# A change to a kernel

A Trainium2 kernel in raw Bass. Each change is traced through the code before it is run; then its result is given, and at the end why.

## The inputs

From the reference program:

~~~python
D_MODEL = 1024
BATCH = 1
SEQ = 256
DEPTH = 4
N_MIXERS = 3
N_A = (DEPTH + 2) // 3
N_B = (DEPTH + 1) // 3
N_C = DEPTH // 3
BLOCK = 128
N_META = 16
PAD = BLOCK - N_META
NEG = -1e30
DEEPNORM_ALPHA = (2.0 * DEPTH) ** 0.25
DEEPNORM_BETA = (8.0 * DEPTH) ** -0.25
LN_EPS = 1e-5
RMS_EPS = 1e-6
FOX_HEADS = 16
FOX_HEAD_DIM = 64
FOX_GATE_BIAS = 4.0
SWA_Q_HEADS = 16
SWA_KV_HEADS = 2
SWA_HEAD_DIM = 64
WINDOW = 128
ROPE_THETA = 500000.0
ROPE_DIM = SWA_HEAD_DIM // 4
MLA_HEADS = 16
MLA_Q_LORA = 384
MLA_KV_LORA = 256
MLA_NOPE = 64
MLA_ROPE = 32
MLA_V = 64
MLA_ROPE_THETA = 10000.0
D_FF = 2816
CONV_W = 3
kernel_name = "hybrid_fox_swa_mla_convffn_trunk"
~~~

The reference program's inputs, by name, type and shape:

~~~text
x: float32 [1, 256, 1024]
meta_tokens: float32 [16, 1024]
ln1_g: float32 [4, 1024]
ln1_b: float32 [4, 1024]
ln2_g: float32 [4, 1024]
ln2_b: float32 [4, 1024]
fox_w_in: float32 [2, 1024, 3088]
fox_b_f: float32 [2, 16]
fox_w_o: float32 [2, 1024, 1024]
swa_w_in: float32 [1, 1024, 1280]
swa_sinks: float32 [1, 16]
swa_w_o: float32 [1, 1024, 1024]
mla_w_a: float32 [1, 1024, 672]
mla_g_q: float32 [1, 384]
mla_g_kv: float32 [1, 256]
mla_w_uq: float32 [1, 384, 1536]
mla_w_ukv: float32 [1, 256, 2048]
mla_w_o: float32 [1, 1024, 1024]
ffn_w_in: float32 [4, 1024, 5632]
ffn_conv_w: float32 [4, 3, 5632]
ffn_conv_b: float32 [4, 5632]
ffn_w_out: float32 [4, 2816, 1024]
~~~

## The kernel

This version passes the check below. Parts that the changes do not touch are left out, as marked.

~~~python
from contextlib import ExitStack
import numpy as np
import concourse.bass as bass
from concourse import mybir
F32 = mybir.dt.float32
F32R = mybir.dt.float32r
ALU = mybir.AluOpType
ACT = mybir.ActivationFunctionType
P = 128
D = 1024
DC = D // P
SEQ = 256
N_META = 16
T = SEQ + N_META
DEPTH = 4
ALPHA = (2.0 * DEPTH) ** 0.25
LN_EPS = 1e-5
RMS_EPS = 1e-6
NEG = -1e30
HEADS = 16
HD = 64
ROPE_DIM = HD // 4
WINDOW = 128
Q_LORA, KV_LORA, MLA_ROPE = 384, 256, 32
D_FF = 2816
FC = D_FF // P
FA = 13
SPLIT = (FA + 1) // 2
# ... lines 29 to 41 stand in the diff
PCOL = (0, P, 3 * P)
PW = PCOL[2] + T
TAIL = T - 2 * P
PT1, PT2, PTW = T, T + P + TAIL, T + P + 2 * TAIL
KINDS = tuple(("fox", "swa", "mla")[i % 3] for i in range(DEPTH))
K_ROWS = {"fox": HD + 1, "swa": HD, "mla": HD + MLA_ROPE}
SCALE = {"fox": HD ** -0.5, "swa": HD ** -0.5, "mla": (HD + MLA_ROPE) ** -0.5}
class Stage:
    def __init__(self, name, panels, units, body=None, banks=BANKS, shift=0):
        self.name, self.panels, self.units, self.banks, self.shift = name, panels, units, banks, shift
        self.body = body or len(panels)
        self.turns = len(panels) // self.body
        self.body_units = units // self.turns
    def new_units(self, j):
        before = {u for p in self.panels[:j] for u, _, _ in p}
        return sorted({u for u, _, _ in self.panels[j]} - before)
def whole(name, n, body=None, banks=BANKS, shift=0):
    return Stage(name, [[(j, k, k) for k in range(DC)] for j in range(n)], n, body, banks, shift)
# ... lines 60 to 62 left out
def latent_pairs(name):
# ... lines 64 to 66 left out
    return Stage(name, [[(u, t, k) for t, k in p] for u, g in enumerate(groups) for p in g], PAIRS + 2, banks=2)
# ... lines 68 to 72 left out
def down(name):
    one = [(u, t, sum(DOWN_TILES[:u]) + t) for u in range(3) for t in range(DOWN_TILES[u])]
    return Stage(name, [[(3 * j + u, t, k) for u, t, k in one] for j in range(DC)], 3 * DC, 4)
MIXER = {
    "fox": [whole("v", 8, 4), whole("qk", 16, banks=2), whole("o", 8, 4)],
    "swa": [whole("vk", 2), whole("q", 8, banks=2), whole("o", 8, 4, shift=2)],
    "mla": [whole("a", 6), latent_pairs("qkv"), whole("o", 8, 4)],
}
FFN = [whole("up", 2 * FC, 4), down("down")]
def plan():
    u = p = 0
    layers = []
    for kind in KINDS:
        stages = {}
        for s in MIXER[kind] + FFN:
            stages[s.name] = (s, u, p)
            u += s.units
            p += len(s.panels)
        layers.append(stages)
    return layers, u, p
LAYERS, N_UNITS, _ = plan()
# ... lines 94 to 100 stand in the diff
    for name, width in (
        ("ident", P), ("ones", P), ("perm_swa", P), ("perm_mla", P),
        ("mask_causal", SW), ("mask_window", SW),
        ("cos_swa", T), ("sin_swa", T), ("cos_mla", T), ("sin_mla", T),
        ("ln", DEPTH * 2 * 2 * DC), ("conv", DEPTH * 2 * FC * 4), ("sinks", HEADS),
        ("gate_b", 2), ("gate_w", 2 * DC * 16), ("rms_g", 5), ("pick", HEADS),
    ):
        at[name] = (n, n + width)
# ... lines 109 to 115 stand in the diff
            return ctx.enter_context(nc.sbuf_tensor(name, shape, dt))
        def sem(name):
            return ctx.enter_context(nc.semaphore(name))
        h_all = sb("h", [P, DC + 2, T])
        h, squares = h_all[:, 0:DC], h_all[:, DC:DC + 2]
        h_hi = sb("h_hi", [P, DC, ROW], F32R)[:, :, 0:T]
        h_lo = sb("h_lo", [P, DC, ROW], F32R)[:, :, 0:T]
        hid_hi = sb("hid_hi", [P, FA, ROW], F32R)[:, :, 0:T]
        hid_lo = sb("hid_lo", [P, FA, ROW], F32R)[:, :, 0:T]
        with nc.sbuf_tensor("keys", [P, HEADS, T], F32) as keys:
            pass
        hid2 = sb("hid2", [P, 2, FC - FA, ROW], F32R)[:, :, :, 0:T]
        queries = sb("queries", [P, HEADS, T])
        q_rope = sb("q_rope", [P, 4, T])
        v_tok = sb("v_tok", [P, 3, D])
        raw = [sb(f"raw{s}", [P, UNIT]) for s in range(RING)]
        w_hi = [sb(f"w_hi{s}", [P, UNIT], F32R) for s in range(RING)]
        w_lo = [sb(f"w_lo{s}", [P, UNIT], F32R) for s in range(RING)]
        cst = sb("cst", [P, N_CONST])
        pick = sb("pick", [P, HEADS], F32R)
        dec = sb("dec", [P, SW], F32R)
        scores = sb("scores", [P, 2, SW])
        probs = sb("probs", [P, 4, PW])
        probs_t = sb("probs_t", [P, 2, PTW])
        stats = sb("stats", [P, 2, 2, 3])
        neg_sinks = sb("neg_sinks", [P, HEADS])
        sink_exp = sb("sink_exp", [P, 2, 3])
        rinv = sb("rinv", [P, 2, 3])
# ... lines 144 to 156 stand in the diff
        gate_w = c("gate_w").rearrange("p (n k m) -> p n k m", n=2, k=DC)
        x_view = x.rearrange("k p t -> p k t")
        raw_landed = [sem(f"raw_landed{s}") for s in range(RING)]
        x_landed = [sem(f"x_landed{n}") for n in range(X_PARTS)]
        const_landed, out_stored = sem("const_landed"), sem("out_stored")
# ... lines 162 to 169 stand in the diff
        taken, scored, masked = sem("taken"), sem("scored"), sem("masked")
        exped, normed, transposed = sem("exped"), sem("normed"), sem("transposed")
        pt_copied, mixed = sem("pt_copied"), sem("mixed")
        o_hi, o_split = sem("o_hi"), sem("o_split")
        v_turned, v_copied = sem("v_turned"), sem("v_copied")
        gate_done, gate_act, decay_done = sem("gate_done"), sem("gate_act"), sem("decay_done")
        swapped, roped, rope_key = sem("swapped"), sem("roped"), sem("rope_key")
        key_roped = sem("key_roped")
        lat_sq, lat_sum, lat_std, lat_hi = (
            sem(n) for n in ("lat_sq", "lat_sum", "lat_std", "lat_hi"))
        conv_begun, silu_done, gate_mul, hid_hi_done, hid_ready = (
            sem(n) for n in ("conv_begun", "silu_done", "gate_mul", "hid_hi_done", "hid_ready"))
        dve_own, act_own, pool_own = sem("dve_own"), sem("act_own"), sem("pool_own")
        class Own:
# ... lines 184 to 195 left out
            def link(self, ins):
                ins.then_inc(self.s, 1)
                self.k += 1
                value = self.i * self.per + (self.off + self.k) if self.looping else self.base + self.k
                self.eng.wait_ge(self.s, value)
        def bank(p, n=BANKS):
            return ps[:, p % n, 0:T]
# ... lines 203 to 220 left out
        def _(sp):
            sp.dma_start(raw[0][:], weights[0]).then_inc(raw_landed[0], 16)
# ... lines 223 to 225 left out
            for u in range(1, RING):
                sp.dma_start(raw[u][:], weights[u]).then_inc(raw_landed[u], 16)
            sp.dma_start(cst[:], consts).then_inc(const_landed, 16)
            def unit(u, s):
                sp.wait_ge(lo_ready, u - (RING - 1))
                src = weights[u] if isinstance(u, int) else weights[bass.ds(u, 1)].rearrange("a p n -> p (a n)")
                sp.dma_start(raw[s][:], src).then_inc(raw_landed[s], 16)
# ... lines 233 to 243 left out
        def _(pe):
            def panel(s, u0, p0, i, j, rhs, ready, t0):
                pn = i * s.body + (p0 + j)
                b = bank(p0 + j + s.shift, s.banks)[:, t0:T]
                if not (isinstance(pn, int) and pn < s.banks):
                    pe.wait_ge(bank_free, pn - (s.banks - 1))
                tiles = s.panels[j]
                new = set(s.new_units(j))
                for n, (u, t, k) in enumerate(tiles):
                    un = i * s.body_units + (u0 + u)
                    first = u in new
                    if first:
                        pe.wait_ge(lo_ready, un + 1)
# ... lines 257 to 259 left out
                    slot = (u0 + u) % RING
                    whi, wlo = w_hi[slot][:, t * P:(t + 1) * P], w_lo[slot][:, t * P:(t + 1) * P]
                    xhi, xlo = (x_part[:, t0:T] for x_part in rhs(k))
                    m = pe.matmul(b, whi, xhi, start=n == 0, stop=False)
                    if first and not (isinstance(un, int) and un == 0):
                        m.then_inc(w_used, 1)
                    pe.matmul(b, whi, xlo, start=False, stop=False)
                    m = pe.matmul(b, wlo, xhi, start=False, stop=n == len(tiles) - 1)
                m.then_inc(panel_done, 1)
            def leading_panels(s, u0, p0, rhs, ready, count, t0, ks=range(DC)):
                for k in ks:
                    ready(k)
                    for j in range(count):
                        b, slot = bank(p0 + j + s.shift)[:, t0:T], (u0 + j) % RING
                        if k == 0:
                            if p0 + j >= BANKS:
                                pe.wait_ge(bank_free, p0 if s.shift else p0 + j - (BANKS - 1))
                            pe.wait_ge(lo_ready, u0 + j + 1)
                        whi, wlo = w_hi[slot][:, k * P:(k + 1) * P], w_lo[slot][:, k * P:(k + 1) * P]
                        xhi, xlo = (x_part[:, t0:T] for x_part in rhs(k))
                        m = pe.matmul(b, whi, xhi, start=k == 0, stop=False)
                        if (k == 0 and j == 0 and u0) or (k == DC - 1 and j):
                            m.then_inc(w_used, 1)
                        pe.matmul(b, whi, xlo, start=False, stop=False)
# ... lines 284 to 297 stand in the diff
                            after(i, j)
                if straight:
                    for i in range(s.turns):
                        turn(i)
                elif lead:
                    turn(0)
                    turns(pe, s.turns, turn, first=1)
                else:
                    turns(pe, s.turns, turn)
            def from_h(k):
                return h_hi[:, k, :], h_lo[:, k, :]
            def from_first(k):
# ... lines 310 to 314 left out
            def norm_ready(n):
                return lambda k: pe.wait_ge(h_ready, 8 * n + k + 1)
            n_v = [0]
            def turn_value(m, where):
                b = ps[:, where]
                for ch in (2, 0, 1):
                    a, e = ch * P, min(T, (ch + 1) * P)
                    t = pe.transpose(b[0:e - a, ch * P:(ch + 1) * P], v_t(m)[:, a:e], ident)
                t.then_inc(v_turned, 1)
            def score(a, kind, hn):
# ... lines 325 to 328 left out
                for ch, (lo, hi) in enumerate(CHUNKS):
                    m = pe.matmul(ps[0:hi - lo, 2 + s, SCOL[ch]:SCOL[ch + 1]], q[:, lo:hi], key[:, 0:hi],
                                  start=True, stop=True)
                m.then_inc(scored, 1)
            def score_pair(a, kind, m):
# ... lines 334 to 341 left out
                for ch, (lo, hi) in enumerate(CHUNKS):
                    hi_q = max(hi, P)
                    for s in range(2):
                        r = HD * s
                        ins = pe.matmul(ps[0:hi_q - lo, 2 + s, SCOL[ch]:SCOL[ch + 1]],
                                        queries[r:r + HD, m, lo:hi_q], keys[r:r + HD, m if fox else m // 4, 0:hi],
                                        start=not fox, stop=not fox or ch == 2)
                ins.then_inc(scored, 2)
            def turn(a, hn):
# ... lines 351 to 354 left out
                b, pr = ps[:, 4 + hn % 2], probs[:, hn % 4]
                def one(col, ch, key, keys_n=P):
                    q = CHUNKS[ch][1] - CHUNKS[ch][0]
                    c0 = PCOL[ch] + key
                    return pe.transpose(b[0:keys_n, col:col + q], pr[0:q, c0:c0 + keys_n], ident[0:q, 0:q])
                one(PT1 + TAIL - P, 1, P)
                one(PTW - P, 2, 2 * P, TAIL)
                one(0, 0, 0)
                one(N_META, 1, 0)
                one(N_META + P, 2, 0)
                one(PT1 + TAIL, 2, P).then_inc(transposed, 1)
            def mix(a, kind, m):
                pe.wait_ge(pt_copied, HEADS * a + 2 * m + 2)
                pe.wait_ge(o_split, PAIRS * a + m)
                for n, (t, lo, c0) in enumerate(((0, 0, 0), (1, P, PT1), (2, 2 * P, PT2))):
                    for s in range(2):
                        hn = 2 * m + s
                        col = (hn // 8 if kind == "swa" else hn) * HD
                        ins = pe.matmul(ps[HD * s:HD * s + HD, 6, lo:T], v_tok[:, t, col:col + HD],
                                        probs_t[:, s, c0:c0 + T - lo], start=n == 0, stop=n == 2)
                ins.then_inc(mixed, 1)
# ... lines 376 to 388 stand in the diff
                    with pe.Fori(0, WARM // 4):
                        for _ in range(4):
                            pe.matmul(ps[:, 7, 0:T], w_hi[slot][:, 0:P], w_hi[slot][:, P:P + T], start=True, stop=True)
            def o_ready(a, kind, k):
                if k == 0:
                    pe.wait_ge(bank_free, LAYERS[a]["o"][2])
                if k == O_LED:
                    turn(a, HEADS - 2)
                    turn(a, HEADS - 1)
                if k == DC - 1:
                    mix(a, kind, PAIRS - 1)
                pe.wait_ge(o_split, PAIRS * a + k + 1)
            def lead_o(a, kind, ks):
                s, u0, p0 = LAYERS[a]["o"]
                t0 = LAST_FROM["o"] if a == DEPTH - 1 else 0
                leading_panels(s, u0, p0, from_first, lambda k: o_ready(a, kind, k), O_LEAD, t0, ks)
            n_swap = [0]
            n_fox = 0
            for a, kind in enumerate(KINDS):
                nr = norm_ready(2 * a)
                if kind == "fox":
                    pv, (sq, uq, pq) = LAYERS[a]["v"][2], LAYERS[a]["qk"]
                    def value(m):
                        pe.wait_ge(bank_free, pv + m + 1)
# ... lines 413 to 433 left out
                    for m in range(PAIRS + 1):
                        if m == 1:
                            pe.wait_ge(decay_done, n_fox + 1)
                        if m:
                            pe.wait_ge(taken, PAIRS * n_fox + m)
                            pe.wait_ge(bank_free, pq + 2 * m)
# ... lines 440 to 462 left out
                elif kind == "swa":
# ... lines 464 to 468 left out
                    def swap(src, done, where=7):
                        pe.wait_ge(bank_free, done)
                        if n_swap[0] >= first_swap + 2:
                            pe.wait_ge(roped, n_swap[0])
                        pe.matmul(ps[:, where, 0:T], perm, src, start=True, stop=True).then_inc(swapped, 1)
# ... lines 474 to 498 left out
                else:
# ... lines 500 to 507 left out
                    def swap(src, done):
                        pe.wait_ge(bank_free, done)
                        pe.wait_ge(roped, n_swap[0])
                        pe.matmul(ps[:, 7, 0:T], perm, src, start=True, stop=True).then_inc(swapped, 1)
# ... lines 512 to 525 left out
                    pe.wait_ge(bank_free, pa + 3)
# ... lines 527 to 529 left out
                    pe.wait_ge(bank_free, pa + 5)
                    for m in range(PAIRS + 1):
# ... lines 532 to 546 left out
                        if m:
                            pe.wait_ge(bank_free, pq + pair_panel_at(m - 1) + 2)
# ... lines 549 to 565 left out
                        if m:
                            pe.wait_ge(bank_free, pq + pair_panel_at(m - 1) + 3)
# ... lines 568 to 583 left out
                output(2 * a + 1, "down", from_hidden, lambda k: pe.wait_ge(hid_ready, FC * a + k + 1))
        @block.scalar
        def _(act):
            own = Own(act, act_own)
            def split_hi(u):
                u, slot, rounds = u
                act.wait_ge(raw_landed[slot], rounds * 16)
                if not (isinstance(u, int) and u < RING):
                    act.wait_ge(w_used, u - (RING - 1))
                act.activation(w_hi[slot][:], raw[slot][:], ACT.Copy).then_inc(hi_ready, 1)
            def units_of(layer, name, i, j):
                s, u0, _ = LAYERS[layer][name]
# ... lines 596 to 602 left out
            def gemm(layer, name, evac=None, links=0, straight=False):
                s, _, p0 = LAYERS[layer][name]
# ... lines 605 to 624 left out
            def exps(a, kind, hn):
# ... lines 626 to 629 left out
                if kind == "swa":
                    a0, _ = CONST["sinks"]
                    act.activation(sink_exp[:, s, :], stats[:, s, 0, :], ACT.Exp, bias=cst[:, a0 + hn:a0 + hn + 1])
                for ch, (lo, hi) in enumerate(CHUNKS):
                    r = hi - lo
                    ins = act.activation(probs[0:r, hn % 4, PCOL[ch]:PCOL[ch] + hi],
                                         scores[0:r, s, SCOL[ch]:SCOL[ch + 1]], ACT.Exp, scale=-1.0,
                                         bias=stats[0:r, s, 0, ch:ch + 1],
                                         accum_out=stats[0:r, s, 1, ch:ch + 1])
                ins.then_inc(exped, 1)
            def copy_turned(a, hn):
# ... lines 641 to 644 left out
                act.activation(probs_t[:, s, 0:PT2], ps[:, 4 + s, 0:PT2], ACT.Copy)
                act.activation(probs_t[0:TAIL, s, PT2:PTW], ps[0:TAIL, 4 + s, PT2:PTW],
                               ACT.Copy).then_inc(pt_copied, 1)
            def out_hi(a, m):
                act.wait_ge(mixed, PAIRS * a + m + 1)
                act.activation(hid_hi[:, m, :], ps[:, 6, 0:T], ACT.Copy).then_inc(o_hi, 1)
            def split_panel(a, name, j):
                for u in units_of(a, name, 0, j):
                    split_hi(u)
            def square(n, k):
                p0 = LAYERS[n // 2]["down" if n % 2 else "o"][2]
                act.wait_ge(bank_free, p0 + k + 1)
                if k >= 2:
                    act.wait_ge(sums_added, 6 * n + max(1, k - 2))
                elif n and k == 1:
                    act.wait_ge(sq_mean_done, n)
                act.activation(squares[:, k % 2, :], h[:, k, :], ACT.Square).then_inc(squared, 1)
            def output(n, stage):
                def after(i, j, pn):
                    k = i * 4 + j
# ... lines 665 to 678 stand in the diff
                    beta = ln_par[:, n, 1, k:k + 1]
                    if last:
                        act.activation(h[:, k, :], h[:, k, :], ACT.Identity, bias=beta).then_inc(out_ready, 1)
                    else:
                        act.activation(h_hi[:, k, :], h[:, k, :], ACT.Identity, bias=beta).then_inc(norm_hi, 1)
            def affine(n, ks):
                for k in ks:
                    act.wait_ge(h_ready, 8 * (n + 1) + k + 1)
                    act.activation(h[:, k, :], h[:, k, :], ACT.Identity,
                                   bias=ln_par[:, n, 1, k:k + 1]).then_inc(affine_done, 1)
            split_hi((0, 0, 1))
            for k in range(DC):
                if k % (DC // X_PARTS) == 0:
                    act.wait_ge(x_landed[k * X_PARTS // DC], 16)
                act.activation(h_hi[:, k, :], h[:, k, :], ACT.Copy).then_inc(norm_hi, 1)
            for u in range(1, AHEAD):
                split_hi((u, u, 1))
            n_fox = 0
            for a, kind in enumerate(KINDS):
                if kind == "fox":
                    pq = LAYERS[a]["qk"][2]
                    def gate_act_ops():
# ... lines 701 to 704 left out
                        bias = cst[0:16, gb:gb + 1]
                        act.activation(z, ps[0:16, 6, 0:T], ACT.Identity, bias=bias)
                        own.link(act.activation(mag, ps[0:16, 6, 0:T], ACT.Abs, bias=bias))
                        own.link(act.activation(e, mag, ACT.Exp, scale=-1.0))
                        own.link(act.activation(u1, e, ACT.Identity, bias=1.0))
                        act.activation(lnu, u1, ACT.Ln).then_inc(gate_act, 1)
                    for m in range(PAIRS):
# ... lines 712 to 714 left out
                        if m == 1 and a == 0:
                            act.wait_ge(const_landed, 16)
                            act.wait_ge(init_done, INITS)
# ... lines 718 to 721 left out
                    def take_q(m):
                        act.wait_ge(panel_done, pq + 2 * m + 1)
                        act.activation(queries[:, m, :], bank(pq + 2 * m, 2), ACT.Copy,
                                       scale=SCALE["fox"]).then_inc(taken, 1)
# ... lines 726 to 772 left out
                else:
                    pa = LAYERS[a]["a"][2]
                    g0 = CONST["rms_g"][0]
                    def open_latent(k):
                        act.wait_ge(panel_done, pa + k + 1)
                        if k >= 4:
                            act.wait_ge(lat_sum, k - 3)
                        act.activation(y[:, k % 4, :], bank(pa + k), ACT.Square).then_inc(lat_sq, 1)
                        act.activation(hid_hi[:, LAT + k, :], bank(pa + k), ACT.Identity,
                                       scale=cst[:, g0 + k:g0 + k + 1]).then_inc(lat_hi, 1)
                    def latent_root(n):
                        act.wait_ge(lat_sum, (3, 5)[n])
                        over = (SCALE["mla"] ** -2, 1.0)[n]
                        act.activation(squares[:, n, :], ps[:, 5 + n, 0:T], ACT.Sqrt,
                                       scale=float(D) / (Q_LORA, KV_LORA)[n] * over,
                                       bias=eps[:, (3, 1)[n]:(4, 2)[n]]).then_inc(lat_std, 1)
# ... lines 789 to 821 left out
                def silu(k, slot):
                    act.wait_ge(bank_free, k * 2 + (pu + 1 - 2 * FC * a))
                    act.activation(y[:, 2 * slot, :], y[:, 2 * slot, :], ACT.Silu).then_inc(silu_done, 1)
# ... lines 825 to 827 left out
                def up_turn(least):
                    def turn(i):
                        for j in range(4):
# ... lines 831 to 836 left out
                            for u in units_of(a, "up", i, j):
# ... lines 838 to 842 left out
                            col = (lambda w: par[:, idx, w:w + 1]) if isinstance(idx, int) else \
                                (lambda w: par[:, bass.ds(idx, 1), w])
                            act.wait_ge(panel_done, i * 4 + (pu + j + 1))
                            act.activation(y[:, j, :], bank(pu + j), ACT.Identity,
                                           scale=col(2), bias=col(3)).then_inc(conv_begun, 1)
                    return turn
                turns(act, 1, up_turn(0))
                turns(act, SPLIT, up_turn(2), first=1)
                turns(act, FC // 2, up_turn(2 * SPLIT), first=SPLIT)
                silu(FC * a + FC - 1, 1)
                hidden_hi(FC * a + FC - 1, hidden(0, FC - 1))
                output(2 * a + 1, "down")
        @block.gpsimd
        def _(pool):
            own = Own(pool, pool_own)
            pool.memset(dec[:].bitcast(F32), 0.0).then_inc(init_done, 1)
            pool.memset(eps[:, 0:1], LN_EPS).then_inc(init_done, 1)
            pool.memset(eps[:, 1:2], RMS_EPS).then_inc(init_done, 1)
# ... lines 861 to 867 stand in the diff
                    pool.tensor_tensor(h[:, k, :], h[:, k, :], mean, ALU.subtract).then_inc(centered, 1)
            pool.wait_ge(init_done, INITS)
            pool.wait_ge(const_landed, 16)
            for a, kind in enumerate(KINDS):
                if kind == "mla":
                    pool.wait_ge(affine_done, 8 * 2 * a)
                    pool.wait_ge(key_roped, 1)
                    for j in range(4):
                        ins = pool.tensor_copy(keys[64:96, 4 * j:4 * j + 4, :],
                                               scores[0:32, 0, 0:T].unsqueeze(1).broadcast_to([32, 4, T]))
                    ins.then_inc(rope_key, 1)
                    pool.wait_ge(rope_key, 1)
                norm(2 * a, "o")
                pu = LAYERS[a]["up"][2]
                def gate(k, slot, hi, lo):
                    pool.wait_ge(bank_free, k * 2 + (pu + 2 - 2 * FC * a))
# ... lines 884 to 886 left out
                    pool.tensor_tensor(gated[:], y[:, 2 * slot, :], y[:, 2 * slot + 1, :],
                                       ALU.mult).then_inc(gate_mul, 1)
                    pool.wait_ge(hid_hi_done, k + 1)
                    pool.tensor_tensor(lo, gated[:], hi.bitcast(F32), ALU.subtract).then_inc(hid_ready, 1)
# ... lines 891 to 901 left out
                norm(2 * a + 1, "down")
        @block.vector
        def _(dve):
            own = Own(dve, dve_own)
            copy = dve.tensor_copy
            def tt(out_, a_, b_, op):
                return dve.tensor_tensor(out_, a_, b_, op)
            def split_lo(u, slot):
                dve.wait_ge(hi_ready, u + 1)
                tt(w_lo[slot][:], raw[slot][:], w_hi[slot][:].bitcast(F32), ALU.subtract).then_inc(lo_ready, 1)
            def split_units(layer, name, i, j):
                s, u0, _ = LAYERS[layer][name]
                for u in s.new_units(j):
                    first = u0 + u + AHEAD
                    if isinstance(i, int) and i * s.body_units + first >= N_UNITS:
                        continue
                    split_lo(i * s.body_units + first, first % RING)
            def gemm(layer, name, evac, links=0, before=None, straight=False, late=None):
                s, u0, p0 = LAYERS[layer][name]
                def turn(i):
                    if links is not None:
# ... lines 923 to 929 stand in the diff
                            for u in s.new_units(j)[:-1]:
                                if i * s.body_units + u0 + u + AHEAD < N_UNITS:
                                    split_lo(i * s.body_units + u0 + u + AHEAD, (u0 + u + AHEAD) % RING)
                            late()
                        if before is not None:
# ... lines 935 to 942 stand in the diff
                else:
                    turns(dve, s.turns, turn)
                if links is not None:
                    own.turned(s.turns)
            def rope(qn, swap_no, cos, sin, dst, rows=P, where=7):
                tt(y[0:rows, 0, :], qn[0:rows], cos[0:rows], ALU.mult)
                dve.wait_ge(swapped, swap_no)
                own.link(tt(y[0:rows, 1, :], ps[0:rows, where, 0:T], sin[0:rows], ALU.mult))
                return tt(dst, y[0:rows, 0, :], y[0:rows, 1, :], ALU.add)
            def mask_scores(a, kind, hn):
                h0, s = HEADS * a, hn % 2
                mask = c("mask_window" if kind == "swa" else "mask_causal")
                dve.wait_ge(scored, h0 + hn + 1)
                for ch, (lo, hi) in enumerate(CHUNKS):
                    r, cols = hi - lo, slice(SCOL[ch], SCOL[ch + 1])
                    ins = dve.tensor_tensor_reduce(
                        out=scores[0:r, s, cols], in0=ps[0:r, 2 + s, cols],
                        in1=mask[0:r, cols], scale=-1.0,
                        scalar=neg_sinks[0:r, hn:hn + 1] if kind == "swa" else 3.0e38, op0=ALU.add, op1=ALU.min,
                        accum_out=stats[0:r, s, 0, ch:ch + 1])
                ins.then_inc(masked, 1)
            def normalise(a, kind, hn):
# ... lines 965 to 967 left out
                if kind == "swa":
                    own.link(tt(rinv[:, s, :], total, sink_exp[:, s, :], ALU.add))
                    total = rinv[:, s, :]
                own.link(dve.reciprocal(rinv[:, s, :], total))
                for ch, (lo, hi) in enumerate(CHUNKS):
                    pr = probs[0:hi - lo, hn % 4, PCOL[ch]:PCOL[ch] + hi]
                    ins = dve.tensor_scalar(pr, pr, rinv[0:hi - lo, s, ch:ch + 1], None, ALU.mult)
                ins.then_inc(normed, 1)
            def out_lo(a, m):
                dve.wait_ge(o_hi, PAIRS * a + m + 1)
                tt(hid_lo[:, m, :], ps[:, 6, 0:T], hid_hi[:, m, :].bitcast(F32), ALU.subtract).then_inc(o_split, 1)
            def output(n, stage):
                def with_square(i):
                    return h_all[:, i:DC + i % 2 + 1:DC + i % 2 - i]
                def add_sums(k):
                    dve.wait_ge(squared, 8 * n + k + 1)
                    if k > 1:
                        dve.wait_ge(sums_added, 6 * n + k - 1)
                    elif n:
                        dve.wait_ge(sq_mean_done, n)
                    tt(totals[:], with_square(0) if k == 1 else totals[:], with_square(k),
                       ALU.add).then_inc(sums_added, 1)
                def before(i, j):
                    k = i * 4 + j
                    if 2 <= k < DC - 1:
                        add_sums(k - 1)
                    if k == 0 and n:
                        dve.wait_ge(affine_done, 8 * n)
                def add_last():
                    add_sums(DC - 2)
                def join(i, j, b, pn):
                    k = i * 4 + j
                    dve.scalar_tensor_tensor(h[:, k, :], h[:, k, :], ALPHA, b,
# ... lines 1001 to 1014 stand in the diff
                                             h_hi[:, k, :].bitcast(F32), ALU.add, ALU.subtract).then_inc(h_ready, 1)
# ... lines 1016 to 1022 stand in the diff
                if not last:
                    lo_part(DC - 1)
            split_lo(0, 0)
            for k in range(DC):
                dve.wait_ge(norm_hi, k + 1)
                tt(h_lo[:, k, :], h[:, k, :], h_hi[:, k, :].bitcast(F32), ALU.subtract).then_inc(h_ready, 1)
            for u in range(1, AHEAD):
                split_lo(u, u)
            n_fox, n_swap, n_v = 0, 0, 0
            for a, kind in enumerate(KINDS):
                if kind == "fox":
                    pq = LAYERS[a]["qk"][2]
                    def decay():
                        z, mag, e, u1, lnu = (y[0:16, 0, :], y[0:16, 1, :], y[0:16, 2, :], y[0:16, 3, :],
                                              gated[0:16, :])
                        zero = squares[0:16, 0, :]
                        dve.wait_ge(gate_act, n_fox + 1)
                        own.link(dve.tensor_scalar(u1, u1, -1.0, None, ALU.add))
                        own.link(dve.tensor_scalar(zero, u1, 0.0, None, ALU.is_equal))
                        tt(lnu, lnu, zero, ALU.add)
                        own.link(tt(u1, u1, zero, ALU.add))
                        own.link(dve.reciprocal(u1, u1))
                        own.link(tt(lnu, lnu, u1, ALU.mult))
                        own.link(tt(lnu, lnu, e, ALU.mult))
                        own.link(dve.tensor_scalar(z, z, -1.0, 0.0, ALU.mult, ALU.max))
                        own.link(tt(lnu, lnu, z, ALU.add))
                        own.link(dve.tensor_scalar(zero, zero, 0.0, 1.0, ALU.mult, ALU.add))
                        if a == 0:
                            own.link(copy(pick[:], c("pick")))
                        row = scores[0:16, 0, :]
                        total = row[:, SCOL[2]:SCOL[3]]
                        own.link(dve.tensor_tensor_scan(total, zero, lnu, 0.0, ALU.mult, ALU.add))
                        copy(row[:, SCOL[0]:SCOL[1]], total[:, 0:CHUNKS[0][1]])
                        own.link(copy(row[:, SCOL[1]:SCOL[2]], total[:, 0:CHUNKS[1][1]]))
                        own.link(copy(dec[0:16], row))
                        tt(dec[32:48], row, dec[0:16].bitcast(F32), ALU.subtract).then_inc(decay_done, 1)
                    def take_v(i, j, b, pn):
# ... lines 1060 to 1062 left out
                        copy(v_t(m), b).then_inc(bank_free, 1)
                    def before_v(i, j):
                        if i * 4 + j == 4:
                            if a == 0:
                                dve.wait_ge(const_landed, 16)
                                dve.wait_ge(init_done, INITS)
# ... lines 1069 to 1072 left out
                    def take_k(m):
                        dve.wait_ge(panel_done, pq + 2 * m + 2)
                        b = bank(pq + 2 * m + 1, 2)
                        copy(keys[:, m, :], b).then_inc(bank_free, 2)
# ... lines 1077 to 1089 left out
                elif kind == "swa":
                    cos, sin = c("cos_swa"), c("sin_swa")
                    pq = LAYERS[a]["q"][2]
                    def vk_evac(i, j, b, pn):
                        copy(v_t(1) if j == 0 else q_rope[:, 0, :], b).then_inc(bank_free, 1)
                    pv = LAYERS[a]["vk"][2]
                    split_units(a, "vk", 0, 0)
                    for j in range(2):
                        dve.wait_ge(panel_done, pv + j + 1)
                        vk_evac(0, j, bank(pv + j), pv + j)
                    split_units(a, "vk", 0, 1)
                    dve.wait_ge(bank_free, pv + 2)
# ... lines 1102 to 1104 left out
                    def rope_keys():
                        own.link(rope(q_rope[:, 0, :], base, cos, sin, q_rope[:, 0, :], where=6))
                        for g in range(2):
                            for r in range(2):
                                ins = copy(keys[64 * r:64 * r + 64, g, :], q_rope[64 * g:64 * g + 64, 0, :])
                        ins.then_inc(roped, 1)
# ... lines 1111 to 1114 left out
                    for m in range(PAIRS + 2):
# ... lines 1116 to 1125 left out
                        if m < PAIRS:
                            split_units(a, "q", 0, m)
                            dve.wait_ge(panel_done, pq + m + 1)
                            dve.tensor_scalar(queries[:, m, :], bank(pq + m, 2), SCALE["swa"], None,
                                              ALU.mult).then_inc(bank_free, 1)
                            dve.wait_ge(bank_free, pq + m + 1)
# ... lines 1132 to 1134 left out
                else:
                    cos, sin = c("cos_mla"), c("sin_mla")
                    g0 = CONST["rms_g"][0]
                    sq, _, pq = LAYERS[a]["qkv"]
# ... lines 1139 to 1144 left out
                    def close_latent(i, j, b, pn):
                        if j == 5:
                            copy(gated[:], b).then_inc(bank_free, 1)
                            return
                        dve.wait_ge(lat_hi, j + 1)
                        dve.scalar_tensor_tensor(hid_lo[:, LAT + j, :], b, cst[:, g0 + j:g0 + j + 1],
                                                 hid_hi[:, LAT + j, :].bitcast(F32), ALU.mult,
                                                 ALU.subtract).then_inc(bank_free, 1)
                    q_rstd, kv_rstd = squares[:, 0, :], squares[:, 1, :]
                    gemm(a, "a", close_latent, links=None, before=before_a, straight=True)
                    def rope_key_rows():
                        dve.wait_ge(bank_free, LAYERS[a]["a"][2] + 6)
                        own.link(tt(scores[0:32, 0, 0:T], gated[0:32, :], cos[0:32], ALU.mult))
                        dve.wait_ge(swapped, base)
                        tt(scores[0:32, 1, 0:T], ps[0:32, 7, 0:T], sin[0:32], ALU.mult).then_inc(roped, 1)
# ... lines 1160 to 1162 left out
                    def take_r(m):
                        dve.wait_ge(panel_done, pq + rope_panel_at(m) + 1)
                        tt(y[:, 2 + m % 2, :], bank(pq + rope_panel_at(m), 2), q_rstd, ALU.mult).then_inc(bank_free, 1)
                    def rope_r(m):
                        dve.wait_ge(bank_free, pq + rope_panel_at(m) + 1)
# ... lines 1168 to 1171 left out
                        for t in range(4):
                            r = slice(32 * t, 32 * t + 32)
                            ins = tt(queries[64:96, 4 * m + t, :], y[r, 0, :], y[r, 1, :], ALU.add)
                        ins.then_inc(roped, 1)
# ... lines 1176 to 1182 left out
                    def take(m, which):
                        j = pair_panel_at(m) + which
                        dve.wait_ge(panel_done, pq + j + 1)
                        b = bank(pq + j, 2)
                        if which == 2:
                            if m >= 4:
                                dve.wait_ge(v_turned, n_v + m - 3)
                            tt(v_t(m), b, kv_rstd, ALU.mult).then_inc(bank_free, 1)
# ... lines 1191 to 1193 left out
                        tt(dst[0:64, 2 * m + 1, :], b[64:128], by[64:128], ALU.mult).then_inc(bank_free, 1)
# ... lines 1195 to 1226 left out
                def conv(i, j, b, pn):
                    idx = i * 4 + j
                    par = conv_par[:, a]
                    col = (lambda w: par[:, idx, w:w + 1]) if isinstance(idx, int) else \
# ... lines 1231 to 1235 left out
                    dve.scalar_tensor_tensor(yj[:, 2:T], b[:, 0:T - 2], col(0), yj[:, 2:T],
                                             ALU.mult, ALU.add).then_inc(bank_free, 1)
# ... lines 1238 to 1242 left out
def units(w, per_unit=1):
    a = panels(w)
    n, _, kt, _ = a.shape
# ... lines 1246 to 1257 left out
def layer_units(a, kind, inp):
# ... lines 1259 to 1279 left out
    up = units(inp["ffn_w_in"][a])
    up = np.stack([up[:FC], up[FC:]], 1).reshape(2 * FC, P, UNIT)
# ... lines 1282 to 1296 left out
    both = []
    for window in (T, WINDOW):
        m = np.full((P, SW), NEG, np.float32)
        for ch, (lo, hi) in enumerate(CHUNKS):
# ... lines 1301 to 1305 left out
def const_block(inp):
    block = np.zeros((P, N_CONST), np.float32)
    def put(name, a, rows=P):
        lo, hi = CONST[name]
# ... lines 1310 to 1352 left out
~~~

## The check

Each version is built for the chip and then run in the instruction-level simulator with its race detector on. The run must end, and the outputs must be finite and agree with the reference within bounds. A version can fail by a data race, a semaphore race, a deadlock, NaN or inf, wrong values, a read of memory that it has not written, or a refusal by the build. The simulator fills memory that was never written with NaN and refuses most reads of bytes that still belong to an earlier tile.

## Change 1, to the kernel above

~~~diff
--- before.py
+++ after.py
@@ -29,13 +29,14 @@
 LAT = 8
 UNIT = 8 * P
 RING = 4
-CENTER_DVE = 5
+CENTER_DVE = 2
 AHEAD = RING - 1
 BANKS = 4
 O_LEAD, O_LED = 2, 6
 X_PARTS = 2
 ROW = 288
 PAIRS = HEADS // 2
+THIRDS = ((0, P), (P, 2 * P), (T - P, T))
 CHUNKS = ((0, N_META), (N_META, N_META + P), (N_META + P, T))
 SCOL = (0, 16, 160, 432)
 SW = SCOL[3]
@@ -94,7 +95,7 @@
 NEXT = [s for a, kind in enumerate(KINDS) for s in
         ("up", MIXER[KINDS[a + 1]][0].name if a + 1 < DEPTH else None)]
 LAST_FROM = {"o": N_META - 2, "up": N_META - 2, "down": N_META}
-WARM = 28
+WARM = 12
 ROPES = [sum({"fox": 0, "swa": 1 + 8, "mla": 1 + 4}[k] for k in KINDS[:a + 1]) for a in range(DEPTH)]
 def const_columns():
     at, n = {}, 0
@@ -109,7 +110,7 @@
         n += width
     return at, n
 CONST, N_CONST = const_columns()
-INITS = 8
+INITS = 9
 def build_program(nc, x, weights, consts, out):
     with ExitStack() as ctx:
         def sb(name, shape, dt=F32):
@@ -144,13 +145,14 @@
         y = sb("y", [P, 4, T])
         gated = sb("gated", [P, T])
         totals = sb("totals", [P, 2, T])
-        rstd = sb("rstd", [P, T])
+        col = sb("col", [P, 3, 3])
+        zero = sb("zero", [P, P])
         eps = sb("eps", [P, 4])
         ps = ctx.enter_context(nc.psum_tensor("ps", [P, 8, 512], F32))
         def c(name, rows=P):
             a, b = CONST[name]
             return cst[0:rows, a:b]
-        mean_sq, mean = y[:, 2, :], y[:, 3, :]
+        mean, rstd = y[:, 3, :], ps[:, 6, 0:T]
         ident, ones = c("ident"), c("ones")
         ln_par = c("ln").rearrange("p (n two k) -> p n two k", two=2, k=DC)
         conv_par = c("conv").rearrange("p (l j w) -> p l j w", l=DEPTH, w=4)
@@ -162,8 +164,9 @@
         hi_ready, lo_ready, w_used = sem("hi_ready"), sem("lo_ready"), sem("w_used")
         panel_done, bank_free = sem("panel_done"), sem("bank_free")
         init_done = sem("init_done")
-        mean_done, mean_squared, mean_copied = sem("mean_done"), sem("mean_squared"), sem("mean_copied")
-        sq_mean_done, var_done, std_done = sem("sq_mean_done"), sem("var_done"), sem("std_done")
+        mean_done, mean_col_done, mean_copied = sem("mean_done"), sem("mean_col_done"), sem("mean_copied")
+        sq_mean_done, var_done, root_done = sem("sq_mean_done"), sem("var_done"), sem("root_done")
+        rstd_done, rstd_spread = sem("rstd_done"), sem("rstd_spread")
         sums_added, centered = sem("sums_added"), sem("centered")
         squared, rescaled, norm_hi = sem("squared"), sem("rescaled"), sem("norm_hi")
         affine_done, h_ready, out_ready = sem("affine_done"), sem("h_ready"), sem("out_ready")
@@ -284,14 +287,43 @@
                         m = pe.matmul(b, wlo, xhi, start=False, stop=k == DC - 1)
                         if k == DC - 1:
                             m.then_inc(panel_done, 1)
+            def leading_from_h(n, s, u0, p0, count, t0):
+                slots = [(u0 + j) % RING for j in range(count)]
+                banks = [bank(p0 + j + s.shift)[:, t0:T] for j in range(count)]
+                for k in range(DC - 1):
+                    at_k = slice(k * P, (k + 1) * P)
+                    pe.wait_ge(norm_hi, 8 * n + k + 1)
+                    for j, (b, slot) in enumerate(zip(banks, slots)):
+                        if k == 0:
+                            if p0 + j >= BANKS:
+                                pe.wait_ge(bank_free, p0 if s.shift else p0 + j - (BANKS - 1))
+                            pe.wait_ge(lo_ready, u0 + j + 1)
+                        m = pe.matmul(b, w_hi[slot][:, at_k], h_hi[:, k, t0:T], start=k == 0, stop=False)
+                        if k == 0 and j == 0 and u0:
+                            m.then_inc(w_used, 1)
+                        pe.matmul(b, w_lo[slot][:, at_k], h_hi[:, k, t0:T], start=False, stop=False)
+                    pe.wait_ge(h_ready, 8 * n + k + 1)
+                    for b, slot in zip(banks, slots):
+                        pe.matmul(b, w_hi[slot][:, at_k], h_lo[:, k, t0:T], start=False, stop=False)
+                at_k = slice((DC - 1) * P, DC * P)
+                pe.wait_ge(h_ready, 8 * n + DC)
+                for j, (b, slot) in enumerate(zip(banks, slots)):
+                    m = pe.matmul(b, w_hi[slot][:, at_k], h_hi[:, DC - 1, t0:T], start=False, stop=False)
+                    if j:
+                        m.then_inc(w_used, 1)
+                    pe.matmul(b, w_hi[slot][:, at_k], h_lo[:, DC - 1, t0:T], start=False, stop=False)
+                    pe.matmul(b, w_lo[slot][:, at_k], h_hi[:, DC - 1, t0:T],
+                              start=False, stop=True).then_inc(panel_done, 1)
             def gemm(layer, name, rhs, ready=None, after=None, lead=0, straight=False, led=0):
                 s, u0, p0 = LAYERS[layer][name]
                 t0 = LAST_FROM.get(name, 0) if layer == DEPTH - 1 else 0
                 def turn(i):
                     for j in range(s.body):
                         if isinstance(i, int) and i == 0 and j < lead:
-                            if j == 0:
+                            if j == 0 and name in ("o", "down"):
                                 leading_panels(s, u0, p0, rhs, ready, lead, t0, range(led, DC))
+                            elif j == 0:
+                                leading_from_h(2 * layer + (name == "up"), s, u0, p0, lead, t0)
                         else:
                             panel(s, u0, p0, i, j, rhs, ready, t0)
                         if after is not None:
@@ -376,13 +408,30 @@
             def output(n, stage, rhs, ready=None, after=None, lead=0, led=0):
                 p0 = LAYERS[n // 2][stage][2]
                 gemm(n // 2, stage, rhs, ready, after, lead=lead, straight=True, led=led)
+                if n == 0:
+                    pe.wait_ge(init_done, INITS)
+                for b in (7, 4):
+                    pe.matmul(ps[:, b, 0:3], zero[:], zero[:, 0:3], start=True, stop=False)
+                def columns(b, src, last=False):
+                    for ch, (lo, hi) in enumerate(THIRDS):
+                        ins = pe.matmul(ps[:, b, ch:ch + 1], src[:, lo:hi], ones[:, 0:1],
+                                        start=False, stop=last and ch == 2)
+                    return ins
                 pe.wait_ge(sums_added, 6 * (n + 1))
+                columns(7, totals[:, 0, :])
+                columns(4, totals[:, 1, :])
                 pe.matmul(ps[:, 5, 0:T], ones, totals[:, 0, :], start=True, stop=False)
-                pe.matmul(ps[:, 6, 0:T], ones, totals[:, 1, :], start=True, stop=False)
                 pe.wait_ge(bank_free, p0 + 8)
+                columns(7, h[:, 7, :], last=True).then_inc(mean_col_done, 1)
+                pe.wait_ge(squared, 8 * n + 8)
+                columns(4, squares[:, 1, :], last=True).then_inc(sq_mean_done, 1)
                 pe.matmul(ps[:, 5, 0:T], ones, h[:, 7, :], start=False, stop=True).then_inc(mean_done, 1)
-                pe.wait_ge(squared, 8 * n + 8)
-                pe.matmul(ps[:, 6, 0:T], ones, squares[:, 1, :], start=False, stop=True).then_inc(sq_mean_done, 1)
+                pe.wait_ge(rstd_done, n + 1)
+                for ch, c0 in enumerate((0, 0, P - TAIL)):
+                    lo, hi = ch * P, min(T, (ch + 1) * P)
+                    ins = pe.matmul(ps[:, 6, lo:hi], col[:, 2, ch:ch + 1].broadcast_to([P, P]),
+                                    ident[:, c0:c0 + hi - lo], start=True, stop=True)
+                ins.then_inc(rstd_spread, 1)
                 if n < 2 * DEPTH - 1:
                     slot = LAYERS[(n + 1) // 2][NEXT[n]][1] % RING
                     pe.wait_ge(hi_ready, LAYERS[(n + 1) // 2][NEXT[n]][1] + 1)
@@ -665,14 +714,12 @@
                     if k:
                         square(n, k - 1)
                 gemm(n // 2, stage, after, straight=True)
-                act.activation(eps[:, 2:3], eps[:, 0:1], ACT.Ln)
+                act.activation(eps[:, 2:3], eps[:, 0:1], ACT.Sqrt)
                 square(n, 7)
+                act.wait_ge(var_done, n + 1)
+                act.activation(col[:, 1, :], col[:, 1, :], ACT.Sqrt, bias=eps[:, 0:1]).then_inc(root_done, 1)
                 act.wait_ge(mean_done, n + 1)
-                act.activation(mean_sq, ps[:, 5, 0:T], ACT.Square).then_inc(mean_squared, 1)
                 act.activation(mean, ps[:, 5, 0:T], ACT.Copy).then_inc(mean_copied, 1)
-                act.wait_ge(var_done, n + 1)
-                own.link(act.activation(rstd[:], rstd[:], ACT.Ln, bias=eps[:, 0:1]))
-                act.activation(rstd[:], rstd[:], ACT.Exp, scale=-0.5).then_inc(std_done, 1)
                 last = n == 2 * DEPTH - 1
                 for k in range(DC):
                     act.wait_ge(rescaled, 8 * n + k + 1)
@@ -861,7 +908,16 @@
             pool.memset(eps[:, 3:4], RMS_EPS * SCALE["mla"] ** -2).then_inc(init_done, 1)
             for buf, value in ((stats, 1.0), (v_tok, 0.0), (probs_t, 0.0), (probs, 0.0)):
                 pool.memset(buf[:], value).then_inc(init_done, 1)
+            pool.memset(zero[:], 0.0).then_inc(init_done, 1)
             def norm(n, stage):
+                st, u0, _ = LAYERS[n // 2][stage]
+                u = u0 + st.units - 1 + AHEAD
+                if u < N_UNITS:
+                    pool.wait_ge(hi_ready, u + 1)
+                    pool.wait_ge(lo_ready, u)
+                    slot = u % RING
+                    pool.tensor_tensor(w_lo[slot][:], raw[slot][:], w_hi[slot][:].bitcast(F32),
+                                       ALU.subtract).then_inc(lo_ready, 1)
                 pool.wait_ge(mean_copied, n + 1)
                 pool.wait_ge(squared, 8 * n + 8)
                 for k in range(CENTER_DVE, DC):
@@ -923,7 +979,6 @@
                         own.turn(i, links)
                     for j in range(s.body):
                         ending = late is not None and i == s.turns - 1 and j == s.body - 1
-                        last_unit = (s.units - 1 + u0 + AHEAD, (s.units - 1 + u0 + AHEAD) % RING)
                         if not ending:
                             split_units(layer, name, i, j)
                         else:
@@ -935,8 +990,6 @@
                             before(i, j)
                         dve.wait_ge(panel_done, i * s.body + (p0 + j + 1))
                         evac(i, j, bank(p0 + j + s.shift), i * s.body + (p0 + j))
-                        if ending and last_unit[0] < N_UNITS:
-                            split_lo(*last_unit)
                 if straight:
                     for i in range(s.turns):
                         turn(i)
@@ -1001,14 +1054,18 @@
                                              ALU.mult, ALU.add).then_inc(bank_free, 1)
                 gemm(n // 2, stage, join, links=None, before=before, straight=True, late=add_last)
                 last = n == 2 * DEPTH - 1
-                dve.wait_ge(mean_squared, n + 1)
+                dve.wait_ge(mean_col_done, n + 1)
+                own.link(copy(col[:, 2, :], ps[:, 7, 0:3]))
+                own.link(tt(col[:, 0, :], col[:, 2, :], col[:, 2, :], ALU.mult))
                 dve.wait_ge(sq_mean_done, n + 1)
-                tt(rstd[:], ps[:, 6, 0:T], mean_sq, ALU.subtract).then_inc(var_done, 1)
+                tt(col[:, 1, :], ps[:, 4, 0:3], col[:, 0, :], ALU.subtract).then_inc(var_done, 1)
+                dve.wait_ge(root_done, n + 1)
+                dve.reciprocal(col[:, 2, :], col[:, 1, :]).then_inc(rstd_done, 1)
                 dve.wait_ge(mean_copied, n + 1)
                 for k in range(CENTER_DVE):
                     ins = tt(h[:, k, :], h[:, k, :], ps[:, 5, 0:T], ALU.subtract)
                 own.link(ins)
-                dve.wait_ge(std_done, n + 1)
+                dve.wait_ge(rstd_spread, n + 1)
                 def lo_part(k):
                     dve.wait_ge(norm_hi, 8 * (n + 1) + k + 1)
                     dve.scalar_tensor_tensor(h_lo[:, k, :], h[:, k, :], ln_par[:, n, 1, k:k + 1],
@@ -1016,7 +1073,7 @@
                 for k in range(DC):
                     if k >= CENTER_DVE:
                         dve.wait_ge(centered, (DC - CENTER_DVE) * n + k - CENTER_DVE + 1)
-                    dve.scalar_tensor_tensor(h[:, k, :], h[:, k, :], ln_par[:, n, 0, k:k + 1], rstd[:],
+                    dve.scalar_tensor_tensor(h[:, k, :], h[:, k, :], ln_par[:, n, 0, k:k + 1], rstd,
                                              ALU.mult, ALU.mult).then_inc(rescaled, 1)
                     if k and not last:
                         lo_part(k - 1)
~~~

### Trace

1. Hunks in order.
 - `CENTER_DVE` 5 to 2, new `THIRDS`, `WARM` 28 to 12, `INITS` 8 to 9.
 - Buffers: `rstd` (SBUF) goes; `col` [128,3,3] and `zero` [128,128] come; `rstd` becomes `ps[:, 6, 0:T]`; `mean_sq` goes.
 - Semaphores: `mean_squared` and `std_done` go; `mean_col_done`, `root_done`, `rstd_done`, `rstd_spread` come.
 - PE: `leading_from_h` replaces `leading_panels` except for "o" and "down"; `output` builds statistics as columns in banks 7 and 4, then spreads rstd into bank 6.
 - ACT: Sqrt on `col[:, 1, :]` instead of Ln and Exp.
 - Pool: memset of `zero`; `norm` splits one weight unit into `w_lo`.
 - DVE: `gemm` drops its last split; column variance, reciprocal, rescale from PSUM.

2. Names and space. `rstd` freed 1088 bytes per partition; `zero` takes 512 and `col` 36, so use shrinks. `col` is rebound as a lambda only inside `turn(i)` in `up_turn` and inside `conv`; `mix` and `one` bind it locally too. `output` on ACT and DVE sees the buffer. `zero` is rebound only inside `decay`.

3. Does 9 match the memsets? `dec`, eps columns 0, 1 and 3, four buffers, then `zero`: 1+3+4+1 = 9. Before the first zero matmul, PE executes `pe.wait_ge(init_done, INITS)` at n == 0; later n follow in PE order.

4. Column arithmetic. `columns(7, totals[:, 0, :])` takes `src[:, lo:hi]` as a 128 by 128 stationary operand and `ones[:, 0:1]` as moving operand, so each output is [128, 1]. Tokens are 0..127, 128..255 and 144..271, and every row of all three columns is written. `ones` seems to carry 1/D, as the `float(D) / Q_LORA` scale in `latent_root` implies.
 Does accumulation survive three separate columns in one bank? The zero matmul with `start=True` clears the bank's bits and writes columns 0:3 on all 128 partitions; everything after has `start=False` and adds. No other start reaches bank 7 or 4 before the read; the intervening start is in bank 5. Only ch == 2 carries `stop`; the Trainium skill's PSUM page says `last_mm` has no observable effect, and `score_pair` has the same single-stop form.

5. The spread. `col[:, 2, ch:ch+1].broadcast_to([P, P])` against `ident[:, c0:c0 + hi - lo]` gives out[m, j] = col[c0+j] on every m. For ch 0 and 1, c0 = 0 and 128 columns are written. For ch 2, lo:hi = 256:272, c0 = 128-16 = 112, and row 112 of the third column is token 144+112 = 256. Correct. Three `start=True` matmuls hit one bank, but none accumulates onto another.
 Could one bad token spread NaN through 0 times NaN? In the last layer, tokens below 14 come from stale bank contents, read whole by `join`. Those banks were filled over 0:T by earlier panels and are finite in the printed code; variance plus eps under Sqrt is then positive for ordinary data. Nothing printed puts NaN there.

6. Statistics handshake, n = 0. PE raises `mean_col_done` to 1 after the bank 7 columns; DVE copies them into `col[:, 2]`, links, squares into `col[:, 0]`, links. PE waits `squared` 8, raises `sq_mean_done`, then `mean_done`. DVE subtracts with one PSUM input (bank 4) and raises `var_done`. ACT has done `square(n, 7)`, waits `var_done`, takes the root, raises `root_done`, then copies bank 5 and raises `mean_copied`. DVE inverts, raises `rstd_done`, waits `mean_copied`; PE spreads and raises `rstd_spread`. No engine waits on a later event of its own: PE issues `mean_done` before it waits `rstd_done`. No cycle, and n = 7 gives the same chain with value 8.

7. Bank conflicts. Bank 7: DVE's read precedes `rstd_done`, and the WARM matmuls into bank 7 follow PE's wait on it. Bank 4: the last ACT readers there are `copy_turned` calls; `mix(7)` waits `pt_copied` for 16 heads before the o panels end. DVE's bank 4 read also precedes `rstd_done`. Bank 5: ACT reads, then DVE reads after `mean_copied`, while PE writes only banks 6, 7 or 0..3. Bank 6: the last mix is drained by `o_split`, waited in `o_ready`.
 The new long read is rstd in bank 6 until rescale k = 7. Who writes bank 6 next? `leading_from_h` writes `bank(...)`, banks 0..3. The swa key swap and `mix` come behind panels that need `h_ready` for k = 7, which follows `rescaled`. The fox gate matmuls for layer 3 lie in left-out lines; whether they wait for all of h is not printed. ACT reads that bank as one 16-row result; a full contraction needs k = 7, yet a start at k = 0 could in principle be early. That remains open.

8. `leading_from_h` counts. `norm_hi` gains 8 from the first copies and 8 per non-final output, so 8n+k+1 with n = 2a or 2a+1 matches `h_ready`. k = 0: `norm_hi` ≥ 8n+1, hi and lo weights run, then `h_ready`, then the lo activations. k = 3 repeats. k = 7: `h_ready` ≥ 8n+8 alone, which DVE raises only after `norm_hi`. `w_used`: one at k = 0 for j = 0 when `u0` is nonzero, one at k = 7 for each other j, as in the old routine. Only the final matmul has `stop` and `panel_done`.

9. The moved split. For "o" u = u0+7+3, for "down" u = u0+23+3; DVE's `new_units(j)[:-1]` leaves out exactly this unit. Is `w_lo[slot]` free? Pool waits `hi_ready` u+1, and ACT raised it only after `w_used` u-3, so the slot's old unit is finished. Operand form equals the pool's own `lo` subtraction, F32R out and bitcast in; no PSUM.
 Can two engines' increments of `lo_ready` mix? `pool.wait_ge(lo_ready, u)` puts DVE's earlier increments first. DVE's next split comes after its waits on `centered`, which pool raises after this split in its own queue. With each core taking its own partitions, completion still joins all cores before each increment. SP, waiting for `lo_ready`, cannot reload `raw` early. PE does not need pool to finish its last panel, so no deadlock.

10. Centring counts. Six `centered` per norm: DVE waits 6n+k-1 for k = 2..7, giving 6n+1..6n+6. Pool's writes to h follow `mean_copied`, hence `mean_done`, hence PE's reads of h[:, 7] and of `totals` and all `add_sums` reads; `squared` 8n+8 covers ACT. `mean` in y[:, 3] is overwritten only after a panel needing h k = 7.

11. Reuse. The next norm's `totals` and `squares[:, 1]` writes wait `sq_mean_done`, whose matmul follows PE's reads of them in PE order. DVE's next `col[:, 2]` write follows `rstd_spread`.

12. Weighing: no printed line yields a fault. The riskiest new access is DVE's long read of bank 6; for the panels printed it is closed by the k = 7 `h_ready` wait, with the hidden gate lines the remaining doubt. The forecast is that the version passes.

Verdict before the run: it passes the check (chance of passing: 84 in 100).

### Result

The version passed the check. It also gave the right result on a Trainium2 chip.

## Why change 1 passed

A near version failed with a data race:

~~~text
PsumBankConflict: PSUM bank conflict (core 0): Activation READ(ps) and the earlier DVE READ(ps) both use PSUM bank 5, partitions 0-31, and nothing orders them: the earlier instruction is DVE instruction #263 and engine Activation is only synchronized with DVE instructions through #260.
Prior Instruction I-12008 : DVE TensorTensor out=[dt.float32@h_set+272:[[2720, 128], [1, 272]]] in=[dt.float32@h_set+272:[[2720, 128], [1, 272]], dt.float32@ps_set+2560:[[4096, 128], [1, 272]]] op=AluOpType.subtract  update:S[dve_own]++1
[cut]
~~~

From that version to this one:

~~~diff
--- before.py
+++ after.py
@@ -1062,5 +1062,5 @@
                 dve.wait_ge(root_done, n + 1)
                 dve.reciprocal(col[:, 2, :], col[:, 1, :]).then_inc(rstd_done, 1)
-                dve.wait_ge(mean_done, n + 1)
+                dve.wait_ge(mean_copied, n + 1)
                 for k in range(CENTER_DVE):
                     ins = tt(h[:, k, :], h[:, k, :], ps[:, 5, 0:T], ALU.subtract)
~~~

The easiest place to break is PSUM bank 5, which holds the broadcast mean. Two engines read it: ACT in `act.activation(mean, ps[:, 5, 0:T], ACT.Copy).then_inc(mean_copied, 1)` and DVE in the centring loop `tt(h[:, k, :], h[:, k, :], ps[:, 5, 0:T], ALU.subtract)`.

The Trainium skill's PSUM page states the rule: two different engines on the same bank and 32-partition quadrant at once collide, reads against reads included. So the two reads must be ordered, although neither changes the data.

`dve.wait_ge(mean_copied, n + 1)` orders them: DVE starts its reads only once ACT's copy has completed. The near version waited on `mean_done`, which PE raises after its matmul into bank 5. That orders both readers after the writer but not against each other. Its message names exactly this pair of reads: Activation READ and DVE TensorTensor subtract on bank 5.

In the kernel before the change, the same `mean_copied` wait stood before the loop.

Banks 7 and 4 need no such guard in the printed norm code, because only DVE reads the columns. Bank 6 is read by DVE after `rstd_spread`.

The trace in hindsight. The forecast was right. Step 7 decided it, with "ACT reads, then DVE reads after `mean_copied`", but gave bank 5 one clause, and step 12 called the read of bank 6 the riskiest. Step 6 has the same wait.

Step 11 is incomplete: "DVE's next `col[:, 2]` write follows `rstd_spread`" holds for the copy of the next norm, but `dve.reciprocal(col[:, 2, :], col[:, 1, :])` comes before that norm's wait; it overwrites the mean, which DVE alone has read by then.

Step 5's "tokens below 14" is false for the last norm: `LAST_FROM["down"]` is `N_META`, so there the tokens below 16 are stale. Step 5's finite-bank argument and step 7's gate doubt rested partly on left-out lines. For the gate the pass shows no conflict in the checker; the chip run gave the right result, which does not prove the order. Step 4's 1/D scale was inferred.

To carry over. When a change rewires waits around a PSUM bank that two engines read, check that a semaphore orders the readers against each other, since waiting on the matmul that wrote the bank does not.
